# A change to a kernel

A Trainium2 kernel in Tile. Each change is traced through the code before it is run; then its result is given, and at the end why.

## The inputs

From the reference program:

~~~python
D_MODEL = 1024
BATCH = 1
SEQ = 1024
DEPTH = 2
GRID_W = 64
CTX_LEN = 256
N_HEADS_ATTN = 8
N_KV = 2
HEAD_DIM = 64
AXIS_DIM = HEAD_DIM // 2
ATTN_W = N_HEADS_ATTN * HEAD_DIM
KV_W = N_KV * HEAD_DIM
WINDOW = 128
QBLOCK = 128
ROPE_BASE = 10000.0
LRU_W = 512
LRU_BLOCKS = 8
LRU_BS = LRU_W // LRU_BLOCKS
CONV_W = 4
CONV_LEFT = 2
LRU_C = 8.0
MIX_IN = ATTN_W + 2 * KV_W + 2 * LRU_W
MIX_OUT = ATTN_W + LRU_W
RWKV_H = 16
RWKV_HD = D_MODEL // RWKV_H
DECAY_LORA = 64
ICLR_LORA = 64
GATE_LORA = 160
GN_EPS = 64e-5
N_EXPERTS = 16
EXPERT_FF = 1024
CAPACITY = 2
NORM_EPS = 1e-6
NEG_INF = -1e30
N_A_LAYERS = (DEPTH + 1) // 2
N_C_LAYERS = DEPTH // 2
kernel_name = 'hybrid_dit_swa_rglru_rwkv7_ecmoe'
~~~

The reference program's inputs, by name, type and shape:

~~~text
x: float32 [1, 1024, 1024]
c: float32 [1, 1024]
ctx: float32 [1, 256, 1024]
c_ctx: float32 [1024]
mod_w: float32 [2, 1024, 6144]
mod_b: float32 [2, 6144]
norm_mix: float32 [2, 1024]
norm_ffn: float32 [2, 1024]
router_w: float32 [2, 1024, 16]
exp_w1: float32 [2, 16, 1024, 1024]
exp_w3: float32 [2, 16, 1024, 1024]
exp_w2: float32 [2, 16, 1024, 1024]
mix_in: float32 [1, 1024, 1792]
mix_out: float32 [1, 1024, 1024]
attn_sink: float32 [1, 8]
lru_conv_w: float32 [1, 4, 512]
lru_conv_b: float32 [1, 512]
lru_wa: float32 [1, 2, 8, 64, 64]
lru_ba: float32 [1, 2, 512]
lru_wi: float32 [1, 2, 8, 64, 64]
lru_bi: float32 [1, 2, 512]
lru_lam: float32 [1, 2, 512]
rw_mu: float32 [1, 6, 1024]
rw_rkv: float32 [1, 3, 1024, 1024]
rw_w0: float32 [1, 2, 1024]
rw_w1: float32 [1, 2, 1024, 64]
rw_w2: float32 [1, 2, 64, 1024]
rw_a0: float32 [1, 2, 1024]
rw_a1: float32 [1, 2, 1024, 64]
rw_a2: float32 [1, 2, 64, 1024]
rw_g1: float32 [1, 1024, 160]
rw_g2: float32 [1, 160, 1024]
rw_kk: float32 [1, 1024]
rw_ka: float32 [1, 1024]
rw_rk: float32 [1, 16, 64]
rw_gn_g: float32 [1, 1024]
rw_gn_b: float32 [1, 1024]
rw_wo: float32 [1, 1024, 1024]
final_norm: float32 [1024]
~~~

## The kernel

This version passes the check below. Parts that the changes do not touch are left out, as marked.

~~~python
from contextlib import ExitStack
from itertools import chain
import numpy as np
import concourse.bass as bass
import concourse.tile as tile
from concourse import mybir
F = mybir.dt.float32
R = mybir.dt.float32r
I32 = mybir.dt.int32
U32 = mybir.dt.uint32
AF = mybir.ActivationFunctionType
ALU = mybir.AluOpType
AX = mybir.AxisListType
PSUM = bass.MemoryType.PSUM
DRAM = bass.MemoryType.DRAM
D = 1024
NLAT = 1024
NCTX = 256
NTOK = NCTX + NLAT
KT = D // 128
# ... lines 21 to 29 left out
    rows, at = ([], []), {}
    def put(g, key, name, idx, n):
        at[key] = g, len(rows[g])
# ... lines 33 to 55 left out
class Gen:
    def __init__(self, ctx, tc, A, out, scratch=None):
        self.ctx, self.tc, self.nc, self.A, self.out = ctx, tc, tc.nc, A, out
        self.cp = ctx.enter_context(tc.tile_pool(name="consts", bufs=1))
# ... lines 60 to 71 left out
        nc, A = self.nc, self.A
        self.ident = self.const("ident", [128, 128])
        nc.sync.dma_start(self.ident, A["ident"])
    def params(self):
        nc, A = self.nc, self.A
        self.pcol = [pool.tile([128, len(rows)], F, name="pcol") for pool, rows in zip((self.lp, self.cp), PROWS)]
        with self.tc.tile_pool(name="prm", bufs=2, side="right") as p, self.tc.tile_pool(name="prmp", bufs=1, space=PSUM) as pp:
# ... lines 79 to 102 left out
    def modulation_prep(self):
        nc, A, tc = self.nc, self.A, self.tc
        self.sT = self.lp.tile([128, 8, 32], F, name="sT")
        nc.gpsimd.memset(self.sT, 0.0)
        with tc.tile_pool(name="mprep", bufs=1, side="right") as p, tc.tile_pool(name="mprepp", bufs=1, space=PSUM) as pp:
            cs = p.tile([16, 128], F, name="cs")
# ... lines 109 to 117 left out
    def modulation(self, l, groups, p, wp, pp, bufs):
        nc, A = self.nc, self.A
        mrow = self.dram(f"m{l}", [2, 6, D])
        for g in groups:
# ... lines 122 to 133 left out
            rows = pt.rearrange("p (q j x) -> p j q x", q=4, j=4)
# ... lines 135 to 142 left out
            if g:
                cc = g - 1
# ... lines 145 to 154 left out
    def split(self, hi, lo, src, sub=None):
        nc = self.nc
        nc.scalar.activation(hi, src, AF.Copy)
        (sub or nc.vector).tensor_tensor(lo, src, hi.bitcast(F), op=ALU.subtract)
    def weights(self, wp, pieces, m=128, sub=None):
        nc = self.nc
        raw = wp.tile([128, KT, m], F, name="wraw", tag="wraw", bufs=2)
# ... lines 162 to 167 left out
    def proj(self, pp, w, x, chunks, m=128, tag="pj", bufs=6):
# ... lines 169 to 173 left out
        for a, b in chunks:
            ps = pp.tile([128, 512], F, name="pj", tag=tag, bufs=bufs)
            for k in range(kt):
                for n, (wt, xt) in enumerate(((whi, xhi), (whi, xlo), (wlo, xhi))):
# ... lines 178 to 183 stand in the diff
        ss = p.tile([128, 1], F, name="ss", tag=tag + "ss", bufs=2)
        nc.scalar.activation(junk, x, AF.Square, accum_out=ss)
        ms = p.tile([128, 1], F, name="ms", tag=tag + "ms", bufs=2)
        nc.vector.tensor_scalar(ms, ss, 1.0 / D, EPS, op0=ALU.mult, op1=ALU.add)
        rs = p.tile([128, 1], F, name="rs", tag=tag + "rs", bufs=2)
        nc.gpsimd.tensor_tensor(rs, ms, self.mhalf, op=ALU.pow)
        return rs
def start(g, hp, xhi, xlo):
    nc, tc, A = g.nc, g.tc, g.A
    def rows(t):
        return A["ctx"][0, 128 * t:128 * t + 128] if t < 2 else A["x"][0, 128 * t - 256:128 * t - 128]
    with ExitStack() as st:
        p = st.enter_context(tc.tile_pool(name="st", bufs=1))
        pp = st.enter_context(tc.tile_pool(name="stp", bufs=1, space=PSUM))
        xs = {}
        def load(t):
            xs[t] = p.tile([128, D], F, name="nx", tag="nx", bufs=5)
            nc.sync.dma_start(xs[t], rows(t))
        g.load_consts()
        g.modulation_prep()
        for t in range(5):
            load(t)
# ... lines 206 to 217 stand in the diff
        mp = st.enter_context(tc.tile_pool(name="mod0", bufs=1, side="right"))
        wp = st.enter_context(tc.tile_pool(name="modw0", bufs=5, side="right"))
        mod = g.modulation(0, (0,), mp, wp, pp, 2)
        for _ in range(KT):
            next(mod)
        g.params()
        for _ in mod:
            pass
        for a, b in ((0, 256), (256, 512), (512, 1024), (1024, 1280)):
            s = 1 if b <= NCTX else 0
            for i in range(KT):
                v = xT[:, i, a:b]
                nc.scalar.activation(xhi[:, i, a:b], v, AF.Identity, scale=g.mc(0, s, 1, i), bias=g.mc(0, s, 0, i))
                nc.vector.tensor_scalar(v, v, g.mc(0, s, 1, i), g.mc(0, s, 0, i), op0=ALU.mult, op1=ALU.add)
                (nc.gpsimd if i % 3 == 2 else nc.vector).tensor_tensor(xlo[:, i, a:b], v, xhi[:, i, a:b].bitcast(F), op=ALU.subtract)
def layer0(g):
    nc, tc, A = g.nc, g.tc, g.A
# ... lines 235 to 240 left out
    with tc.tile_pool(name="l0h", bufs=1) as hp:
# ... lines 242 to 245 left out
        with tc.tile_pool(name="w0", bufs=2, reuse_waits="tile") as wp, tc.tile_pool(name="l0w", bufs=2, reuse_waits="tile") as sp, tc.tile_pool(name="l0p", bufs=2, space=PSUM) as pp:
# ... lines 247 to 285 left out
class LruPrep:
    def __init__(self, g):
        nc, tc, A = g.nc, g.tc, g.A
        self.g = g
        def setup(sp):
            g.bdhi = g.bdp.tile([128, 16, 128], R, name="bdhi")
            g.bdlo = g.bdp.tile([128, 16, 128], R, name="bdlo")
            with tc.tile_pool(name="bd", bufs=1) as p:
# ... lines 294 to 357 left out
        nc.scalar.activation(av, r, AF.Exp, scale=g.sp4n[:, c:c + 1], bias=g.sp4n[:, c:c + 1])
        nc.scalar.activation(r, r, AF.Tanh, scale=g.sp4[:, c:c + 1], bias=g.sp4[:, c:c + 1])
# ... lines 360 to 366 left out
        nc.scalar.activation(r, r, AF.Sqrt, scale=0.25)
# ... lines 368 to 380 left out
def attention(g, fetch):
    nc, tc, A = g.nc, g.tc, g.A
# ... lines 383 to 385 left out
    with ExitStack() as stack, tc.tile_pool(name="att", bufs=1, reuse_waits="tile") as p, tc.tile_pool(name="atp", bufs=1, space=PSUM) as pp:
        late = [p.tile([128, 4, 640], F, name="P", tag="P", bufs=2)]
        late.append(p.tile([128, 4, 128], F, name="at", tag="at", bufs=2))
# ... lines 389 to 415 left out
        for t0 in range(0, 10, 4):
# ... lines 417 to 430 left out
            P = p.tile([128, 4, 640], F, name="P", tag="P", bufs=2)
# ... lines 432 to 471 left out
        wp = stack.enter_context(tc.tile_pool(name="modw", bufs=3, side="right"))
# ... lines 473 to 476 left out
            at = p.tile([128, 4, 128], F, name="at", tag="at", bufs=2)
# ... lines 478 to 484 left out
        for _ in steps:
# ... lines 486 to 488 left out
        self.g, self.p, self.pp = g, p, pp
        self.eps = p.tile([128, 1], F, name="gneps")
        g.nc.gpsimd.memset(self.eps, GN_EPS)
    def load(self, t0):
        g, nc, p = self.g, self.g.nc, self.p
        y, z = (p.tile([128, D], F, name=n, tag=n, bufs=2) for n in ("gny", "gnz"))
        for t, n in ((y, "y0"), (z, "y1")):
            nc.sync.dma_start(t, g.dram(n, [NLAT // 64, 64, 4, 2, 128]).rearrange("c t g i k -> (c t) (g i k)")[t0:t0 + 128])
        bo, gt = (p.tile([128, KT, 128], F, name=n, tag=n, bufs=2) for n in ("gnb", "gng"))
        for t, n in ((bo, "bon"), (gt, "gT")):
            nc.sync.dma_start(t, g.dram(n, [8, 128, NLAT])[:, :, t0:t0 + 128].rearrange("k p t -> p k t"))
        return y, z, bo, gt
# ... lines 501 to 521 left out
        nc.gpsimd.tensor_tensor(bo, bo, gt, op=ALU.mult)
        return bo
def out_weights(g, p, l, ks, wsrc, bufs=3):
# ... lines 525 to 539 left out
def mix_out(g, l, tp, wsrc, res_l, res_c, w=None):
    nc, tc, A = g.nc, g.tc, g.A
# ... lines 542 to 545 left out
    order = [(t, 0) for t in range(2, 10)] + ([(0, 1), (1, 1)] if l == 0 else [])
# ... lines 547 to 549 left out
    with tc.tile_pool(name="mo", bufs=1, reuse_waits="tile") as p, tc.tile_pool(name="mop", bufs=1, space=PSUM) as pp:
        gn = HeadNorm(g, p, pp) if l else None
        loaded, ready = {}, {}
        def load(n):
            if n >= len(order):
                return
            t, s = order[n]
            if l:
                parts = gn.load(128 * t - NCTX)
            else:
                parts = p.tile([128, KT, 128], F, name="ct", tag="ct", bufs=3)
                nc.sync.dma_start(parts, cat[:, :, 128 * t:128 * t + 128].rearrange("k p t -> p k t"))
            x = p.tile([128, D], F, name="x", tag="x", bufs=4)
            r0 = 128 * t - (NCTX if s == 0 else 0)
            nc.sync.dma_start(x, (res_l if s == 0 else res_c)[r0:r0 + 128])
            loaded[n] = parts, x
# ... lines 566 to 624 left out
            ls = p.tile([128, 128], F, name="ls", tag="ls", bufs=2)
# ... lines 626 to 666 left out
            xn = p.tile([128, D], F, name="xn", tag="xn", bufs=3)
# ... lines 668 to 688 left out
        rp = g.routep
# ... lines 690 to 725 left out
        nc, ident = self.g.nc, self.g.ident
# ... lines 727 to 733 left out
class Moe:
    def __init__(self, g, l, p, pp, route):
        self.g, self.nc, self.l, self.p, self.pp = g, g.nc, l, p, pp
        self.ctxt = len(route) > 1
# ... lines 738 to 753 left out
    def load(self, src, n, sub=None):
        nc, p = self.nc, self.p
        raw = p.tile([128, n, 2048 // n], F, name="raw", tag="raw", bufs=8 if self.ctxt else 12)
        nc.sync.dma_start(raw, src.rearrange("(k p) n -> p k n", p=128))
        hi = p.tile([128, n, 2048 // n], R, name="ehi", tag="ehi", bufs=3)
        lo = p.tile([128, n, 2048 // n], R, name="elo", tag="elo", bufs=3)
        self.g.split(hi, lo, raw, sub)
        return raw, hi, lo
# ... lines 762 to 765 left out
        return self.pp.tile([128, 512], F, name="tr", tag="tr", bufs=1 if self.ctxt else 2)
# ... lines 767 to 785 left out
    def gather(self, e):
# ... lines 787 to 793 left out
        xc = None
        if self.ctxt:
            cg = p.tile([32, D], F, name="cg", tag="cg", bufs=2)
            nc.gpsimd.indirect_dma_start(out=cg, out_offset=None, in_=self.hr[1], in_offset=IO(ap=self.route[1].idx[0:32, e:e + 1], axis=0))
            xc = p.tile([128, KT, 32], F, name="xc", tag="xc", bufs=2)
# ... lines 799 to 804 left out
        nc, p, pp, g = self.nc, self.p, self.pp, self.g
# ... lines 806 to 836 left out
    def run(self):
        nc, p, pp, g = self.nc, self.p, self.pp, self.g
# ... lines 839 to 841 left out
        nxt = self.gather(0)
        for e in range(NE):
            x, xc = nxt
            hT = [self.hidden(e, half, x, xc) for half in range(2)]
            if e + 1 < NE:
                nxt = self.gather(e + 1)
# ... lines 848 to 861 left out
            ys = p.tile([128, D], F, name="ys", tag="ys", bufs=2)
# ... lines 863 to 869 left out
def moe(g, l, route):
    with g.tc.tile_pool(name=f"moe{l}", bufs=1, reuse_waits="tile") as p, g.tc.tile_pool(name=f"moep{l}", bufs=1, space=PSUM) as pp:
        Moe(g, l, p, pp, route).run()
def w_rows0(A):
    W = A["mix_out"][0]
    def src(k):
        if k < 4:
            return [(slice(0, 64), W[64 * k:64 * k + 64]), (slice(64, 128), W[256 + 64 * k:320 + 64 * k])]
        return [(slice(0, 128), W[128 * k:128 * k + 128])]
    return src
C = 64
# ... lines 881 to 885 left out
class Proj1:
    def __init__(self, g):
        self.g, self.nc, self.tc, self.A = g, g.nc, g.tc, g.A
        self.hD = g.dram("h1T", [8, 128, NTOK])
        self.gT = g.dram("gT", [8, 128, NLAT])
        self.bon = g.dram("bon", [8, 128, NLAT])
        self.iAR = g.dram("iAR", [4, 128, 20, 4, 2 * C])
        self.iBK = g.dram("iBK", [4, 128, 20, 4, 2 * C])
        self.iV = g.dram("iV", [4, 128, 10, 4, 2 * C])
        g.gC = g.wkvp.tile([128, 20, 16], F, name="gC")
# ... lines 896 to 915 stand in the diff
                        continue
                    out, src = h[:, i, lo - a + 1:hi - a + 1], ps[:, lo - c0:hi - c0]
                    if i % 2:
# ... lines 919 to 924 stand in the diff
        self.bp = bp
        self.rst = bp.tile([128, 384], F, name="rst")
        nc.sync.dma_start(self.rst, A["rst"])
        self.bones = bp.tile([128, 128], F, name="bones")
        nc.sync.dma_start(self.bones, A["bones"])
        self.hsum = bp.tile([128, 8, 16], F, name="hsum")
# ... lines 931 to 943 stand in the diff
                nc.vector.tensor_scalar(t[:, 8 * k:8 * k + 8], g.pc(key, 0, 8), a, b, op0=ALU.mult, op1=ALU.add)
            return t
        self.zb = cols("zb", [(("w0", 0), 0.5, 0.0), (("w0", 1), 0.5, 0.0), (("a0", 0), 0.5, 0.0), (("a0", 1), 0.5, 0.0)])
        self.kac = cols("kac", [("rw_ka", 0.5, 0.0), ("rw_ka", -0.5, 1.0), ("rw_kk", -0.5, 0.0)])
        self.gm = [bp.tile([128, 6, C + 1], F, name=f"gm{k}") for k in range(2)]
        for t in self.gm:
            nc.gpsimd.memset(t[:, :, 0:1], 1.0)
        self.ngm = self.nw = 0
# ... lines 952 to 983 left out
        raw = self.bp.tile([128, KT, 128], F, name="wraw", tag="wraw", bufs=2)
# ... lines 985 to 997 left out
        ps = [pp.tile([128, 512], F, name="pj", tag="pj", bufs=4)[:, :b - a] for a, b in chunks]
# ... lines 999 to 1003 left out
    def lora_raw(self, p):
        out = []
        for n in ("rw_w1", "rw_a1"):
            w = p.tile([128, KT, 128], F, name="wraw", tag="wraw", bufs=2)
            for d in range(2):
                self.nc.sync.dma_start(w[:, :, 64 * d:64 * d + 64], self.A[n][0, d].rearrange("(k p) m -> p k m", p=128))
            out.append(w)
        return out
    def lora(self, pp, sp, hx, rel, raws):
        nc, bp = self.nc, self.bp
        self.tw, self.ta = ([bp.tile([128, 640], R, name=f"{n}{d}", tag=f"{n}{d}", bufs=1) for d in range(2)] for n in ("tw", "ta"))
        for j, w, out, fn in ((1, raws[0], self.tw, AF.Tanh), (4, raws[1], self.ta, AF.Copy)):
# ... lines 1016 to 1021 left out
            for q, (s, e) in enumerate(rel):
                t = sp.tile([128, 384], F, name="lt", tag="lt", bufs=2)[:, :e - s]
                nc.scalar.activation(t, ps[q], fn)
                for d in range(2):
                    own, oth = slice(64 * d, 64 * d + 64), slice(64 - 64 * d, 128 - 64 * d)
# ... lines 1027 to 1038 left out
        ps = [pp.tile([128, 512], F, name="pj", tag="pj", bufs=4)[:, :e - s] for s, e in lat]
# ... lines 1040 to 1049 left out
        self.gs = gs = sp.tile([128, 640], R, name="gs", tag="gs", bufs=1)
# ... lines 1051 to 1063 left out
        g, nc, A = self.g, self.nc, self.A
        gh, gl, gs = self.gh, self.gl, self.gs
# ... lines 1066 to 1086 left out
                    t = sp.tile([128, 384], F, name="gt", tag="gt", bufs=3)[:, :e - s]
# ... lines 1088 to 1112 left out
        nc, A = self.nc, self.A
# ... lines 1114 to 1123 left out
    def values(self, pp, sp, x, xr, a, s0, pcs, raws, last):
# ... lines 1125 to 1129 left out
        low = self.low_raw(sp, 1)
        wv, wr = (self.weights(w) for w in raws)
        raws = [self.rkv(2, 1), self.rkv(0, 1)]
        ps = self.project(pp, wv, x, rel)
# ... lines 1134 to 1139 left out
        for n, u in enumerate(units):
# ... lines 1141 to 1147 left out
            nxt = units[n + 1] if n < 15 else None
# ... lines 1149 to 1151 left out
            if nxt:
                nxt.scans()
            if i < 7:
                if q == 0:
                    ps = self.project(pp, wv, x, rel)
                    wr = self.weights(raws[1])
                    w2 = self.low_weights(sp, low)
                    if i < 6:
                        raws[1] = self.rkv(0, i + 2)
                        low = self.low_raw(sp, i + 2)
# ... lines 1162 to 1167 left out
            elif q == 0:
                last()
            u.bonus()
    def run(self):
        tc, nc = self.tc, self.nc
        xkD = self.g.dram("xk1", [KT, 128, 640])
        hD = self.g.dram("h1", [KT, 128, 641])
        def pool(name, side="left"):
# ... lines 1176 to 1182 stand in the diff
                s0 = max(a, NCTX) - a
                lat = [c for c in rel if c[0] >= s0]
                right = ExitStack()
                hp = right.enter_context(pool("l1h", "right"))
                h = hp.tile([128, KT, 642], F, name="h")
                xx = hp.tile([128, KT, 640], F, name="xx")
                hx = h, xx
                gx = ExitStack()
                def gate():
                    self.gp = gp = gx.enter_context(pool("l1g", "right"))
                    raws = self.gate_raw(gp)
                    yield
                    self.gate1(pp, sp, gp, hx, s0, lat, raws)
# ... lines 1196 to 1210 stand in the diff
                                pass
                            xk = self.mix_split(hx, 2, mp, "mv", sp)
                            for _ in norm:
# ... lines 1214 to 1216 left out
                        def steps():
                            for k in range(KT):
# ... lines 1219 to 1223 left out
                                if k % 2:
                                    yield
                            r2.close()
                            yield from gate()
                        ahead = [self.rkv(1, 0), self.rkv(1, 1)]
                    else:
                        def steps():
                            for k in range(KT):
                                nc.sync.dma_start(h[:, k, 0:641], hD[k])
                            low = self.lora_raw(sp)
# ... lines 1234 to 1243 left out
                with ExitStack() as xs:
                    self.gate2(pp, self.gp, a, lat)
                    gx.close()
                    raws = self.rkv(2, 0), self.rkv(0, 0)
                    xp = xs.enter_context(pool("l1x"))
# ... lines 1249 to 1251 left out
                    with pool("l1v", "right") as sp:
# ... lines 1253 to 1256 left out
                        if n == 0:
                            xk = []
                            for k in range(KT):
                                t = xp.tile([128, 640], F, name="xkt", tag="xkt", bufs=3)
                                nc.sync.dma_start(t, xkD[k])
                                xk.append(self.parts(mp, "mv", t, k))
class Unit:
    def __init__(self, P, pp, sp, i, q, s, e):
        self.P, self.g, self.nc, self.pp, self.sp, self.i, self.q = P, P.g, P.nc, pp, sp, i, q
        self.s, self.e, self.n, self.t0 = s, e, e - s, P.a + s - NCTX
        self.nch = self.n // C
# ... lines 1268 to 1273 stand in the diff
    def view(self, t, d):
        return (t if d == 0 else t[:, self.n - 1::-1]).rearrange("p (c t) -> p c t", t=C)
    def value(self, ps):
        nc = self.nc
        pg, un = self.at
        for d in range(2):
            vv = self.tile("vv", 2 - d, f"vv{d}")
            nc.scalar.copy(vv if d == 0 else vv[:, self.n - 1::-1], ps)
# ... lines 1282 to 1288 stand in the diff
    def rates(self, w2):
        nc, P, i, n = self.nc, self.P, self.i, self.n
        rb = self.pp.tile([128, 512], F, name="m", tag="m", bufs=2)[:, :n]
        nc.tensor.matmul(rb, P.hbc[:, i], P.rn[:, self.s:self.e], start=True, stop=True)
        self.nk = self.tile("nk")
        nc.vector.scalar_tensor_tensor(self.nk, rb, P.kac[:, 16 + i:17 + i], self.kt, op0=ALU.mult, op1=ALU.mult)
        self.th = []
        for m in range(4):
            src = (P.tw, P.ta)[m // 2][m % 2]
# ... lines 1298 to 1301 left out
            nc.scalar.activation(t, z, AF.Tanh, scale=0.5, bias=P.zb[:, 8 * m + i:8 * m + i + 1])
            self.th.append(t)
    def scans(self):
        nc, P, i, n = self.nc, self.P, self.i, self.n
        self.L, self.kd = [], []
        for d in range(2):
# ... lines 1308 to 1310 left out
            nc.vector.tensor_tensor_scan(L, P.rst[:, :n], sw if d == 0 else sw[:, n - 1::-1], 0.0, op0=ALU.mult, op1=ALU.add)
            self.L.append(L)
        for d in range(2):
# ... lines 1314 to 1317 left out
            self.kd.append(kd)
# ... lines 1319 to 1322 left out
    def decays(self):
        nc, P, nch = self.nc, self.P, self.nch
        for d in range(2):
            L = self.L[d]
            nc.scalar.activation(P.gm[d][:, :nch, 1:], L.rearrange("p (c t) -> p c t", t=C), AF.Exp, scale=-DECAY)
            nc.scalar.activation(L, L, AF.Exp, scale=DECAY)
            nc.gpsimd.tensor_copy(self.g.gC[:, self.cs[d], 2 * self.i + d], P.gm[d][:, :nch, C])
    def images(self):
        nc, P, nch = self.nc, self.P, self.nch
        pg, un = self.at
        for d in range(2):
            cs, gm = self.cs[d], P.gm[d]
            ig = self.L[d].rearrange("p (c t) -> p c t", t=C)
            ar = self.sp.tile([128, 6, 2 * C], F, name="ar", tag="ar", bufs=2)
            bk = self.sp.tile([128, 6, 2 * C], F, name="bk", tag="bk", bufs=2)
            nc.vector.scalar_tensor_tensor(ar[:, :nch, 0:C], gm[:, :nch, 0:C], 2.0, self.view(self.nk, d), op0=ALU.mult, op1=ALU.mult)
# ... lines 1339 to 1350 stand in the diff
        nc, P, g, i, n, ks = self.nc, self.P, self.g, self.i, self.n, self.ks
        nc.vector.scalar_tensor_tensor(ks, self.rt, g.pc("rw_rk", i), ks, op0=ALU.mult, op1=ALU.mult)
        bp = self.pp.tile([128, 512], F, name="m", tag="m", bufs=2)[:, :n]
        nc.tensor.matmul(bp, P.bones, ks, start=True, stop=True)
# ... lines 1355 to 1372 stand in the diff
                f(*a)
        else:
            f(*a)
    def __init__(self, g, p, pp):
        nc, A = g.nc, g.A
        self.g, self.p, self.pp = g, p, pp
        self.iAR = g.dram("iAR", [4, 128, 20, 4, 2 * C])
        self.iBK = g.dram("iBK", [4, 128, 20, 4, 2 * C])
# ... lines 1381 to 1394 stand in the diff
    def next(self, name):
        n = len(self.ring[name])
        t = self.ring[name][self.at[name] % n]
        if self.at[name] < n:
            (self.g.nc.vector, self.g.nc.gpsimd)[self.at[name] % 2].memset(t, 0.0)
        self.at[name] += 1
        return t
    def new_batch(self, groups):
        return dict(groups=groups, lab=self.p.tile([128, 32, C], F, name="lab", tag="lab", bufs=2), gr=[])
    def prep(self, b):
        g, nc, p, pp = self.g, self.g.nc, self.p, self.pp
        lab = b["lab"]
        k0 = len(b["gr"])
        pg, c0 = b["groups"][k0]
        ctxt = c0 < 4
        w = C if ctxt else 2 * C
        grs = []
        bk = p.tile([128, 2, 4, 2 * C], F, name="bk", tag="bk", bufs=self.NBK)
        src = self.iBK[pg, :, c0:c0 + 2].rearrange("p c u t -> p (c u) t")
        dst = bk.rearrange("p c u t -> p (c u) t")
# ... lines 1415 to 1417 left out
        for k in range(2):
            c = c0 + k
            ar = p.tile([128, 4, 4 * C], F, name="ar", tag="ar", bufs=self.NG)
            nc.gpsimd.memset(ar[64:128, :, 0:w], 0.0)
            nc.gpsimd.memset(ar[0:64, :, 2 * C:2 * C + w], 0.0)
# ... lines 1423 to 1454 stand in the diff
            grs[k]["bkt"] = bkt
        b["gr"] += grs
    def values(self, grs):
        g, nc, p, pp = self.g, self.g.nc, self.p, self.pp
        pg, c0 = grs[0]["pg"], grs[0]["c"]
        for gr in grs:
# ... lines 1461 to 1467 stand in the diff
            r = slice(64 * k, 64 * k + 64)
            nc.scalar.copy(grs[k]["sv"][64:128, :, 0:C], tp[r, :, 0:C])
            nc.scalar.copy(grs[k]["sv"][0:64, :, C:], tp[r, :, C:])
        if c0 == 0:
            nc.vector.memset(grs[0]["sv"][0:64, :, 0:C], 0.0)
            nc.vector.memset(grs[0]["sv"][64:128, :, C:], 0.0)
    def solve(self, b):
        nc, p, pp = self.g.nc, self.p, self.pp
        lab = b["lab"]
        dtb, db = self.next("dtb"), self.next("db")
        b["dtb"] = dtb
        lp = p.tile([128, 32, 32], F, name="lp", tag="lp", bufs=1)
        rp = p.tile([128, 32, 32], F, name="rp", tag="rp", bufs=1)
        for q in range(4):
            r = slice(32 * q, 32 * q + 32)
            o = 32 * (q % 2)
            nc.vector.transpose(lp[r], lab[r, :, o:o + 32].rearrange("p u t -> p t u"))
# ... lines 1485 to 1487 left out
        for k in range(31):
# ... lines 1489 to 1491 left out
            nc.vector.tensor_tensor(t, lp[:, k + 1:, k:k + 1].to_broadcast([128, n, w]), rp[:, k:k + 1, 0:w].to_broadcast([128, n, w]), op=ALU.mult)
            nc.vector.tensor_tensor(rp[:, k + 1:, 0:w], rp[:, k + 1:, 0:w], t, op=ALU.subtract)
        for q in (0, 2):
            r = slice(32 * q, 32 * q + 32)
            nc.vector.transpose(db[r, :, 16 * q:16 * q + 32].rearrange("p u s -> p s u"), rp[r].rearrange("p t s -> p s t"))
        for q in range(4):
# ... lines 1498 to 1512 stand in the diff
            nc.scalar.copy(dtb[64:96, us, 32:64], tp[32:64, :, 32:64])
# ... lines 1514 to 1520 stand in the diff
        X, U, S, Y = (ps[:, k] for k in range(4))
        for h, d in HD:
            u = 2 * i + d
            nc.tensor.matmul(X[R[h], C * d:C * d + C], ar[:, u, 2 * C * h:2 * C * h + C], sv[:, u, C * h:C * h + C], start=True, stop=True)
        xbd = self.next("xbd")
        nc.scalar.copy(xbd[R[0], :, 0:C], X[R[0]].rearrange("p (d v) -> p d v", d=2))
        nc.scalar.copy(xbd[R[1], :, C:], X[R[1]].rearrange("p (d v) -> p d v", d=2))
        for d in range(2):
            nc.tensor.matmul(U[R[d]], dtb[:, gr["lu"] + 2 * i + d], xbd[:, d], start=True, stop=True)
        if ys is not None:
            for h, d in HD:
                u = 2 * i + d
                nc.tensor.matmul(Y[R[d], C * h:C * h + C], ar[:, u, 2 * C * h + C:2 * C * h + 2 * C], sv[:, u, C * h:C * h + C], start=h == 0, stop=False)
        if nxt is not None:
            pgt = p.tile([128, 2, C], F, name="pg", tag="pg", bufs=3)
            for h in range(2):
                gc = g.gC[R[h], c, 4 * gr["pg"] + 2 * i:4 * gr["pg"] + 2 * i + 2, None]
                nc.gpsimd.tensor_tensor(pgt[R[h]], sv[R[h], us, C * h:C * h + C], gc.to_broadcast([64, 2, C]), op=ALU.mult)
        for h, d in HD:
            nc.scalar.copy(sv[R[h], 2 * i + d, C * h:C * h + C], U[R[d], C * h:C * h + C])
        if nxt is not None:
            for h, d in HD:
                u = 2 * i + d
                nc.tensor.matmul(S[R[h], C * d:C * d + C], bkt[:, u, C * h:C * h + C], sv[:, u, C * h:C * h + C], start=ys is None, stop=ys is None)
# ... lines 1545 to 1551 stand in the diff
        if ys is not None:
            nc.scalar.copy(ys[:, c % 2, i], Y)
    def finish(self, pg, ys, n):
        for d in range(2):
            y = self.g.dram(f"y{d}", [NLAT // C, C, 4, 2, 128])[:, :, pg]
            r = slice(64 * d, 64 * d + 64)
            for k in range(2):
# ... lines 1559 to 1582 stand in the diff
                self.hp(self.PRI, self.prep, bs[k])
                done += 1
# ... lines 1585 to 1593 stand in the diff
            nb = bs.get(k + 1)
            while vat < min(len(order), at + self.VA + 1):
                vk, vn = order[vat]
                if vn % 2 == 0:
                    self.hp(self.PRV, self.values, bs[vk]["gr"][vn:vn + 2])
                vat += 1
# ... lines 1600 to 1625 stand in the diff
    xl = g.dram("xl", [NLAT, D])
    with tc.tile_pool(name="fin", bufs=1) as p:
        fn = p.tile([128, D], F, name="fn")
        nc.sync.dma_start(fn, A["final_norm"].partition_broadcast(128))
        for t in range(8):
            x = p.tile([128, D], F, name="fx", tag="fx", bufs=4)
            nc.sync.dma_start(x, xl[128 * t:128 * t + 128])
            rs = g.rstd(p, x, "z")
            nc.vector.scalar_tensor_tensor(x, x, rs, fn, op0=ALU.mult, op1=ALU.mult)
            nc.sync.dma_start(g.out[0, 128 * t:128 * t + 128], x)
def hybrid(ctx, tc, A, out):
    g = Gen(ctx, tc, A, out)
    nc = tc.nc
    g.zero = g.const("zero", [128, 1])
    nc.gpsimd.memset(g.zero, 0.0)
    g.mhalf = g.const("mhalf", [128, 1])
    nc.gpsimd.memset(g.mhalf, -0.5)
    xl, xc = g.dram("xl", [NLAT, D]), g.dram("xc", [NCTX, D])
    def topk_pool(l):
        return tc.tile_pool(name=f"tk{l}", bufs=1, side="right")
    with ExitStack() as tk:
        with ExitStack() as st:
            with tc.tile_pool(name="layer0", bufs=1) as g.lp:
                layer0(g)
                tp = tk.enter_context(topk_pool(0))
                wp = st.enter_context(tc.tile_pool(name="mwa", bufs=1, side="right", reuse_waits="tile"))
# ... lines 1652 to 1658 left out
    with tc.tile_pool(name="wkvp", bufs=1) as g.wkvp:
        layer1_proj(g)
        layer1_wkv(g)
    with tc.tile_pool(name="route1", bufs=1) as g.routep:
# ... lines 1663 to 1666 left out
def shape_constants():
# ... lines 1668 to 1694 left out
    bo = np.kron(np.eye(2, dtype=np.float32), np.ones((64, 64), np.float32))
# ... lines 1696 to 1722 left out
~~~

## The check

Each version is built for the chip and then run in the instruction-level simulator with its race detector on. The run must end, and the outputs must be finite and agree with the reference within bounds. A version can fail by a data race, a semaphore race, a deadlock, NaN or inf, wrong values, a read of memory that it has not written, or a refusal by the build. The simulator fills memory that was never written with NaN and refuses most reads of bytes that still belong to an earlier tile. Tile gives a tile its slot at its first write; tiles of one tag take their slots in the order in which the code first writes them, while other ready work may be reordered; a deadlock over slots is found when the kernel is built. The race detector takes semaphore waits and drains, with what follows from them, as order. Queue order serves between TensorE's matmuls and transposes, except in the row-tile case below; on another engine it does not order a compute instruction's write after an earlier compute instruction's read, whatever the distance. It also counts as data races, when nothing orders them, two engines on one PSUM bank and 32-partition quadrant, reads included; two matmuls from different row tiles of one tiling mode into one bank and quadrant; and two Pool instructions in which different Q7 cores both read or both write the same 16 partitions, the cores being counted from each operand's start partition. A wait on an engine's compute instruction covers its earlier compute instructions. Most reads of SBUF or PSUM bytes last written under another tensor's name are refused, padding included.

## Change 1, to the kernel above

~~~diff
--- before.py
+++ after.py
@@ -178,6 +178,10 @@
                     nc.tensor.matmul(ps[:m, :b - a], wt[:, k, :m], xt[:, k, a:b], start=k == 0 and n == 0, stop=k == kt - 1 and n == 2)
             out.append(ps)
         return out
+    def scale(self, p, rs):
+        t = p.tile([128, 128], F, name="dg", tag="dg", bufs=2)
+        self.nc.vector.tensor_scalar(t, self.ident, rs, None, op0=ALU.mult)
+        return t
     def rstd(self, p, x, tag):
         nc = self.nc
         junk = p.tile([128, D], F, name="junk", tag="junk", bufs=1)
@@ -206,12 +210,11 @@
         xT = p.tile([128, KT, NTOK], F, name="xT")
         for t in range(10):
             x = xs.pop(t)
-            rs = g.rstd(p, x, "n")
-            nc.scalar.activation(x, x, AF.Copy, scale=rs)
+            rs = g.scale(p, g.rstd(p, x, "n"))
             for h in range(2):
                 ps = pp.tile([128, 512], F, name="nps", tag="nps", bufs=4)
                 for k in range(4):
-                    nc.tensor.transpose(ps[:, 128 * k:128 * k + 128], x[:, 512 * h + 128 * k:512 * h + 128 * k + 128], g.ident)
+                    nc.tensor.matmul(ps[:, 128 * k:128 * k + 128], x[:, 512 * h + 128 * k:512 * h + 128 * k + 128], rs, start=True, stop=True)
                 nc.vector.tensor_copy(xT[:, 4 * h:4 * h + 4, 128 * t:128 * t + 128], ps.rearrange("p (k t) -> p k t", t=128))
             if t < 5:
                 load(t + 5)
@@ -896,20 +899,25 @@
     def norm(self, p, pp):
         g, nc = self.g, self.nc
         xl, xc = g.dram("xl", [NLAT, D]), g.dram("xc", [NCTX, D])
+        rows = []
+        def load(t):
+            if t < 10:
+                rows.append(p.tile([128, D], F, name="nx", tag="nx", bufs=4))
+                nc.sync.dma_start(rows[t], xc[128 * t:128 * t + 128] if t < 2 else xl[128 * t - 256:128 * t - 128])
+        for t in range(4):
+            load(t)
+        yield
         for t0 in (0, 2, 4, 6, 8):
             xs = []
             for t in (t0, t0 + 1):
-                x = p.tile([128, D], F, name="nx", tag="nx", bufs=4)
-                nc.sync.dma_start(x, xc[128 * t:128 * t + 128] if t < 2 else xl[128 * t - 256:128 * t - 128])
-                rs = g.rstd(p, x, "n")
-                nc.scalar.activation(x, x, AF.Copy, scale=rs)
-                xs.append(x)
+                x = rows[t]
+                xs.append((x, g.scale(p, g.rstd(p, x, "n"))))
             c0 = 128 * t0
             s = 1 if t0 < 2 else 0
             for i in range(KT):
                 ps = pp.tile([128, 512], F, name="nps", tag="pj", bufs=4)[:, :256]
-                for j, xn in enumerate(xs):
-                    nc.tensor.transpose(ps[:, 128 * j:128 * j + 128], xn[:, 128 * i:128 * i + 128], g.ident)
+                for j, (x, rs) in enumerate(xs):
+                    nc.tensor.matmul(ps[:, 128 * j:128 * j + 128], x[:, 128 * i:128 * i + 128], rs, start=True, stop=True)
                 for h, a in zip(self.hs, (0, 640)):
                     lo, hi = max(c0, a - 1), min(c0 + 256, a + 641)
                     if lo >= hi:
@@ -919,6 +927,8 @@
                         nc.scalar.activation(out, src, AF.Identity, scale=g.mc(1, s, 1, i), bias=g.mc(1, s, 0, i))
                     else:
                         nc.vector.tensor_scalar(out, src, g.mc(1, s, 1, i), g.mc(1, s, 0, i), op0=ALU.mult, op1=ALU.add)
+            for t in (t0 + 4, t0 + 5):
+                load(t)
             yield
     def consts(self, bp):
         g, nc, A = self.g, self.nc, self.A
@@ -931,13 +941,10 @@
         nc.sync.dma_start(self.hsum, A["hsum"])
         self.hbc = bp.tile([128, 8, 128], R, name="hbc")
         self.rn = bp.tile([128, 640], R, name="rn")
-        with self.tc.tile_pool(name="l1c", bufs=1) as p:
-            t = p.tile([128, 8, 128], F, name="hbcf")
-            nc.sync.dma_start(t, A["hbc"])
-            nc.vector.tensor_copy(self.hbc, t)
-            z = p.tile([128, 640], F, name="zf")
-            nc.gpsimd.memset(z, 0.0)
-            nc.gpsimd.tensor_copy(self.rn, z)
+        t = bp.tile([128, KT, 128], F, name="hbcf", tag="wraw", bufs=2)
+        nc.sync.dma_start(t, A["hbc"])
+        nc.vector.tensor_copy(self.hbc, t)
+        nc.gpsimd.tensor_copy(self.rn, g.zero.to_broadcast([128, 640]))
         def cols(name, parts):
             t = bp.tile([128, 8 * len(parts)], F, name=name)
             for k, (key, a, b) in enumerate(parts):
@@ -1176,7 +1183,6 @@
             return tc.tile_pool(name=name, bufs=1, side=side, reuse_waits="tile")
         with ExitStack() as ms, tc.tile_pool(name="l1p", bufs=1, space=PSUM) as pp:
             bp = ms.enter_context(pool("l1b"))
-            self.consts(bp)
             mp = self.mp = ms.enter_context(pool("l1m"))
             for n, (a, b, pcs) in enumerate(HALVES):
                 rel = [(s - a, e - a) for s, e in pcs]
@@ -1196,15 +1202,18 @@
                     yield
                 with pool("l1k") as sp:
                     if n == 0:
-                        low = self.lora_raw(bp)
                         r2 = ExitStack()
                         h2p = r2.enter_context(pool("l1h2", "right"))
                         h2 = h2p.tile([128, KT, 642], F, name="h2")
                         self.hs = (h, h2)
                         with pool("l1n", "right") as p:
                             norm = self.norm(p, pp)
-                            for _ in range(3):
-                                next(norm)
+                            next(norm)
+                            self.consts(bp)
+                            next(norm)
+                            low = self.lora_raw(bp)
+                            next(norm)
+                            next(norm)
                             for k in range(KT):
                                 self.shifts(xx, h, a, b, k)
                             for _ in self.lora(pp, sp, hx, rel, low):
@@ -1268,6 +1277,7 @@
         self.lat = self.t0 >= 0
         self.cs = [slice(c, c + self.nch) for c in (chunk0(P.a + s, P.a + e, d) for d in range(2))]
         self.at = i // 2, 2 * (i % 2)
+        self.store = P.nc.sync.dma_start
         self.kt = P.kt[:, i, s:e]
     def tile(self, name, bufs=2, tag=None):
         return self.sp.tile([128, 384], F, name=name, tag=tag or name, bufs=bufs)[:, :self.n]
@@ -1282,7 +1292,7 @@
             if d == 0:
                 self.vv = vv
             c0 = self.cs[d].start // 2
-            nc.sync.dma_start(self.P.iV[pg, :, c0:c0 + self.n // 128, un + d], vv.rearrange("p (c t) -> p c t", t=128))
+            self.store(self.P.iV[pg, :, c0:c0 + self.n // 128, un + d], vv.rearrange("p (c t) -> p c t", t=128))
     def receptance(self, pr):
         self.rt = self.tile("rt")
         self.nc.scalar.copy(self.rt, pr)
@@ -1339,12 +1349,12 @@
             if self.lat:
                 ro = ar[:, :nch, C:] if d == 0 else ar[:, :nch, 2 * C - 1:C - 1:-1]
                 nc.vector.tensor_tensor(ro, gm[:, :nch, 1:], self.view(self.rt, d), op=ALU.mult)
-                nc.sync.dma_start(P.iAR[pg, :, cs, un + d], ar[:, :nch])
+                self.store(P.iAR[pg, :, cs, un + d], ar[:, :nch])
             else:
-                nc.sync.dma_start(P.iAR[pg, :, cs, un + d, 0:C], ar[:, :nch, 0:C])
+                self.store(P.iAR[pg, :, cs, un + d, 0:C], ar[:, :nch, 0:C])
             nc.vector.tensor_tensor(bk[:, :nch, 0:C], self.view(self.th[2 + d], d), ig, op=ALU.mult)
             nc.vector.tensor_tensor(bk[:, :nch, C:], self.view(self.kd[d], d), ig, op=ALU.mult)
-            nc.sync.dma_start(P.iBK[pg, :, cs, un + d], bk[:, :nch])
+            self.store(P.iBK[pg, :, cs, un + d], bk[:, :nch])
     def bonus(self):
         if not self.lat:
             return
@@ -1355,18 +1365,27 @@
         bo = self.tile("bo", 1)
         nc.vector.tensor_tensor(bo, bp, self.vv, op=ALU.mult)
         nc.scalar.activation(bo, bo, AF.Identity, bias=g.pc("rw_gn_b", i))
-        nc.sync.dma_start(P.bon[i][:, self.t0:self.t0 + n], bo)
+        self.store(P.bon[i][:, self.t0:self.t0 + n], bo)
 def layer1_proj(g):
     Proj1(g).run()
 class Wkv:
-    NG = 15
-    NBK = 2
-    NSV = 6
-    VA = 3
+    NG = 18
+    MG = 2
+    NYS = 2
+    NBK = 1
+    NSV = 5
+    NX = 4
+    NT = 2
+    NWB = 1
+    XB = 2
+    VA = 5
     SOLVE_AT = 8
     PRI = 0
     PRV = 0
-    PRS = 50
+    PRS = 0
+    PRJ = 0
+    J0 = 7
+    JOIN_AT = 8
     def hp(self, n, f, *a):
         if n:
             with self.g.tc.high_priority(offset=n):
@@ -1381,14 +1400,12 @@
         self.iV = g.dram("iV", [4, 128, 10, 4, 2 * C])
         self.mask = p.tile([128, 2, 2 * C], F, name="wmask")
         nc.sync.dma_start(self.mask, A["wmask"])
-        self.sctx = p.tile([128, 4, C], F, name="sctx")
         self.ring = {}
         self.at = {}
-        self.persist("lrb", [128, 4, 2 * C], self.NG)
-        self.persist("wb", [128, 8, C], 1)
+        self.persist("wb", [128, 8, C], self.NWB)
         self.persist("db", [128, 32, C], 1)
         self.persist("dtb", [128, 32, C], 2)
-        self.persist("xbd", [128, 2, 2 * C], 4)
+        self.persist("xbd", [128, 2, 2 * C], self.XB)
     def persist(self, name, shape, n):
         self.ring[name] = [self.p.tile(shape, F, name=f"{name}{k}") for k in range(n)]
         self.at[name] = 0
@@ -1423,32 +1440,29 @@
             for h in range(2):
                 r = slice(64 * h, 64 * h + 64)
                 nc.sync.dma_start(ar[r, :, 2 * C * h:2 * C * h + w], self.iAR[pg, r, c, :, 0:w])
-            lrb = None if ctxt else self.next("lrb")
+            lrb = None if ctxt else p.tile([128, 4, C], F, name="lrb", tag="lrb", bufs=self.NG)
             ls = slice(4 * (k0 + k), 4 * (k0 + k) + 4)
-            gp = pp.tile([128, 4, 256], F, name="G", tag="G", bufs=1)
+            gt, bufs, gw = ("XS", self.NX, w) if b["groups"][0] == (0, 0) else ("G", 1, 2 * C)
+            gp = pp.tile([128, 4, 2, gw], F, name="G", tag=gt, bufs=bufs)
             for u in range(4):
-                if ctxt:
-                    rhs = ar[:, u].rearrange("p (h x) -> p h x", h=2)[:, :, 0:C]
-                    nc.tensor.matmul(gp[:, u].rearrange("p (h x) -> p h x", h=2)[:, :, 0:C], bk[:, k, u], rhs, start=True, stop=True)
-                else:
-                    nc.tensor.matmul(gp[:, u], bk[:, k, u], ar[:, u], start=True, stop=True)
+                nc.tensor.matmul(gp[:, u, :, 0:w], bk[:, k, u], ar[:, u].rearrange("p (h x) -> p h x", h=2)[:, :, 0:w], start=True, stop=True)
             HH = [(h, slice(64 * h, 64 * h + 64), slice(64 - 64 * h, 128 - 64 * h), 2 * C * h) for h in range(2)]
             for h, own, oth, cc in HH:
-                nc.scalar.copy(lab[own, ls, :], gp[own, :, cc:cc + C])
+                nc.scalar.copy(lab[own, ls, :], gp[own, :, h, 0:C])
                 if not ctxt:
-                    nc.scalar.copy(lrb[own, :, C * h:C * h + C], gp[own, :, cc + C:cc + 2 * C])
+                    nc.scalar.copy(lrb[own], gp[own, :, h, C:])
             for h, own, oth, cc in HH:
-                o4, g4 = (t[oth, :, cc:cc + w].rearrange("p (i d) t -> p i d t", d=2) for t in (ar, gp))
+                o4, g4 = (t.rearrange("p (i d) t -> p i d t", d=2) for t in (ar[oth, :, cc:cc + w], gp[oth, :, h, 0:w]))
                 nc.vector.tensor_tensor(o4, g4, self.mask[oth, None, :, 0:w].to_broadcast([64, 2, 2, w]), op=ALU.mult)
             if not ctxt:
                 for h, own, oth, cc in HH:
-                    lb = lrb[own, :, C * h:C * h + C].rearrange("p (i d) t -> p i d t", d=2)
+                    lb = lrb[own].rearrange("p (i d) t -> p i d t", d=2)
                     nc.gpsimd.tensor_tensor(lb, lb, self.mask[own, None, :, C:].to_broadcast([64, 2, 2, C]), op=ALU.mult)
             grs.append(dict(pg=pg, c=c, ar=ar, lrb=lrb, lu=4 * (k0 + k)))
         nc.gpsimd.tensor_tensor(bk, bk, g.gC[:, c0:c0 + 2, 4 * pg:4 * pg + 4, None].to_broadcast([128, 2, 4, 2 * C]), op=ALU.mult)
         for k in range(2):
             bkt = p.tile([128, 4, 2 * C], F, name="bkt", tag="bkt", bufs=self.NG)
-            tp = pp.tile([128, 4, 128], F, name="T", tag="T", bufs=2)
+            tp = pp.tile([128, 4, 128], F, name="T", tag="T", bufs=self.NT)
             for u in range(4):
                 nc.tensor.transpose(tp[:, u], bk[:, k, u], g.ident)
             nc.scalar.copy(bkt, tp)
@@ -1461,7 +1475,7 @@
             gr["sv"] = p.tile([128, 4, 2 * C], F, name="sv", tag="sv", bufs=self.NSV)
         vt = p.tile([128, 4, 2 * C], F, name="vt", tag="vt", bufs=1)
         nc.sync.dma_start(vt, self.iV[pg, :, c0 // 2])
-        tp = pp.tile([128, 4, 128], F, name="T", tag="T", bufs=2)
+        tp = pp.tile([128, 4, 128], F, name="T", tag="T", bufs=self.NT)
         for u in range(4):
             nc.tensor.transpose(tp[:, u], vt[:, u], g.ident)
         for k in range(2):
@@ -1498,15 +1512,19 @@
             r = slice(32 * q, 32 * q + 32)
             o = 32 * (q % 2)
             nc.vector.transpose(dtb[r, :, o:o + 32].rearrange("p u t -> p t u"), rp[r])
+        b["db"] = db
+    def join(self, b):
+        nc, pp = self.g.nc, self.pp
+        lab, db, dtb = b["lab"], b["db"], b["dtb"]
         for u0 in range(0, 32, 8):
             us = slice(u0, u0 + 8)
-            tp = pp.tile([128, 8, C], F, name="T", tag="T", bufs=2)
+            tp = pp.tile([128, 8, C], F, name="T", tag="T", bufs=self.NT)
             for u in range(8):
                 nc.tensor.matmul(tp[0:64, u], lab[:, u0 + u], db[:, u0 + u], start=True, stop=True)
             wb = self.next("wb")
             nc.scalar.copy(wb[32:64, :, 0:32], tp[32:64, :, 0:32])
             nc.scalar.copy(wb[96:128, :, 32:64], tp[32:64, :, 32:64])
-            tp = pp.tile([128, 8, C], F, name="T", tag="T", bufs=2)
+            tp = pp.tile([128, 8, C], F, name="T", tag="T", bufs=self.NT)
             for u in range(8):
                 nc.tensor.matmul(tp[0:64, u], wb[:, u], dtb[:, u0 + u], start=True, stop=True)
             nc.scalar.copy(dtb[0:32, us, 32:64], tp[0:32, :, 32:64])
@@ -1514,7 +1532,7 @@
     def step(self, b, gr, i, nxt, ys):
         g, nc, p, pp = self.g, self.g.nc, self.p, self.pp
         ar, lrb, bkt, sv, c, dtb = gr["ar"], gr["lrb"], gr["bkt"], gr["sv"], gr["c"], b["dtb"]
-        ps = pp.tile([128, 4, 2 * C], F, name="XS", tag="XS", bufs=4)
+        ps = pp.tile([128, 4, 2 * C], F, name="XS", tag="XS", bufs=self.NX)
         HD = [(h, d) for h in range(2) for d in range(2)]
         R = [slice(0, 64), slice(64, 128)]
         us = slice(2 * i, 2 * i + 2)
@@ -1545,7 +1563,7 @@
         if ys is not None:
             for h, d in HD:
                 u = 2 * i + d
-                nc.tensor.matmul(Y[R[d], C * h:C * h + C], lrb[:, u, C * h:C * h + C], sv[:, u, C * h:C * h + C], start=False, stop=h == 1)
+                nc.tensor.matmul(Y[R[d], C * h:C * h + C], lrb[R[h], u], sv[R[h], u, C * h:C * h + C], start=False, stop=h == 1)
         if nxt is not None:
             for h in range(2):
                 nc.vector.tensor_tensor(nxt(R[h], C * h), S[R[h]].rearrange("p (d v) -> p d v", d=2), pgt[R[h]], op=ALU.add)
@@ -1559,24 +1577,15 @@
                 self.g.nc.sync.dma_start(y[n + k if d == 0 else NLAT // C - 1 - n - k], ys[r, k])
     def run(self):
         p, nc = self.p, self.g.nc
-        plan = []
-        for pp2 in range(2):
-            a = 2 * pp2
-            plan.append([(a, 0), (a, 1), (a + 1, 0), (a + 1, 1), (a, 2), (a, 3), (a + 1, 2), (a + 1, 3)])
-            for pg in (a, a + 1):
-                for c0 in (4, 12):
-                    plan.append([(pg, c0 + j) for j in range(8)])
-        order = []
-        for k, gs in enumerate(plan):
-            o = [0, 2, 1, 3, 4, 6, 5, 7] if gs[0][1] == 0 else list(range(8))
-            order += [(k, n) for n in o]
+        plan = [[(a + j % 4 // 2, c0 + 2 * (j // 4) + j % 2) for j in range(8)] for a in (0, 2) for c0 in range(0, 20, 4)]
+        order = [(k, n) for k in range(len(plan)) for n in (0, 2, 1, 3, 4, 6, 5, 7)]
+        ys = {}
         bs = {}
         pre = [(k, n) for k in range(len(plan)) for n in range(0, 8, 2)]
-        done = solved = vat = 0
-        ys = None
+        done = solved = joined = vat = 0
         def ahead(at, wait):
-            nonlocal done, solved
-            while done < len(pre) and 2 * done + 2 <= at + self.NG:
+            nonlocal done, solved, joined
+            while done < len(pre) and 2 * done + self.MG <= at + self.NG:
                 k, n = pre[done]
                 if n == 0:
                     bs[k] = self.new_batch(plan[k])
@@ -1585,9 +1594,15 @@
                 if done == 4:
                     self.solve(bs[0])
                     solved = 1
+                if done == self.J0:
+                    self.join(bs[0])
+                    joined = 1
             while solved < done // 4 and at >= 8 * (solved - 1) + wait:
                 self.hp(self.PRS, self.solve, bs[solved])
                 solved += 1
+            while joined < solved and at >= 8 * (joined - 1) + self.JOIN_AT:
+                self.hp(self.PRJ, self.join, bs[joined])
+                joined += 1
         for at, (k, n) in enumerate(order):
             ahead(at, self.SOLVE_AT)
             b = bs[k]
@@ -1600,26 +1615,18 @@
             gr = b["gr"][n]
             pg, c = gr["pg"], gr["c"]
             if c >= 4 and c % 2 == 0:
-                ys = p.tile([128, 2, 2, 128], F, name="ys", tag="ys", bufs=2)
-            if c == 4 and pg % 2:
-                for h in range(2):
-                    r = slice(64 * h, 64 * h + 64)
-                    nc.vector.tensor_copy(gr["sv"][r, :, C * h:C * h + C], self.sctx[r])
-            if c == 3 and pg % 2:
-                to = (self.sctx, False)
-            elif c == 19:
-                to = None
-            else:
-                to = ([x for bb in (b, nb) if bb for x in bb["gr"] if (x["pg"], x["c"]) == (pg, c + 1)][0]["sv"], True)
+                ys[pg] = p.tile([128, 2, 2, 128], F, name="ys", tag="ys", bufs=self.NYS)
+            to = None
+            if c < 19:
+                to = [x for bb in (b, nb) if bb for x in bb["gr"] if (x["pg"], x["c"]) == (pg, c + 1)][0]["sv"]
             for i in range(2):
                 us = slice(2 * i, 2 * i + 2)
-                nxt = to and ((lambda r, o, t=to[0], us=us: t[r, us, o:o + C]) if to[1] else (lambda r, o, t=to[0], us=us: t[r, us]))
-                self.step(b, gr, i, nxt, ys if c >= 4 else None)
+                self.step(b, gr, i, to and (lambda r, o, us=us: to[r, us, o:o + C]), ys[pg] if c >= 4 else None)
             if c >= 4 and c % 2:
-                self.finish(pg, ys, c - 5)
+                self.finish(pg, ys[pg], c - 5)
 def layer1_wkv(g):
     nc, tc, A = g.nc, g.tc, g.A
-    with tc.tile_pool(name="wkv", bufs=1) as p, tc.tile_pool(name="wkvq", bufs=1, space=PSUM) as pp:
+    with tc.tile_pool(name="wkv", bufs=1, reuse_waits="tile") as p, tc.tile_pool(name="wkvq", bufs=1, space=PSUM, reuse_waits="tile") as pp:
         Wkv(g, p, pp).run()
 def final_norm(g):
     nc, tc, A = g.nc, g.tc, g.A
~~~

### Trace

1. The hunks, in order.
 - `Gen.scale` is new: tag "dg", 2 bufs, [128,128], `ident * rs` on VectorE.
 - `start`: the scaling and transpose become a matmul of `x` by diag(rs).
 - `Proj1.norm`: rows prefetched in tag "nx" (4 bufs), one extra yield, same diag matmul.
 - `consts`: `hbcf` moves to tag "wraw" of `bp`; `rn` is filled from `g.zero`; `consts` and `lora_raw` are called between `next(norm)` calls.
 - `Unit`: `self.store` names `sync.dma_start`.
 - `Wkv` constants: NG 18, MG 2, NBK 1, NSV 5, XB 2, VA 5, J0 7, JOIN_AT 8.
 - `prep`: `lrb` becomes a rotating [128,4,64] tile; `gp` is tag "XS" for the batch starting (0,0), else "G" with 1 buf.
 - `solve` is split into `solve` and `join`; tag "T" keeps 2 slots.
 - `step`: the Y matmul contracts over `R[h]` only.
 - `run`: new plan, `ys` per pg, `sctx` gone. The wkv pools take `reuse_waits="tile"`.

2. Diag matmul. `matmul(out, x_slice, rs)` gives x_slice.T @ diag(rs), so column t is scaled by rs[t], as the old transpose of the scaled row. `ident` is loaded and both operands are fp32 SBUF. One [128,512] fp32 tile is one bank, and each matmul is start and stop on its own columns with nothing accumulated later. The value holds.

3. `norm` prefetch. Rows 0 to 3 fill the 4 slots. After t0=0, rows 4 and 5 take the slots of rows 0 and 1, whose readers precede. The last trip calls `load(10)` and `load(11)`, closed by `if t < 10`. Two diags per trip fit "dg" with 2 bufs. Four `next` calls now equal the former three trips of data: one preload plus t0=0,2,4, columns 0 to 767, covering the first half's 641.

4. `consts`. `hbcf` is [128,8,128], the shape of "wraw". `lora_raw(bp)` then takes two "wraw" tiles; the first fits beside `hbcf`, the second waits for the copy to `hbc`, which depends on nothing later. `g.zero` is memset in `hybrid` before the call. Nothing printed in `norm` reads `bp`.

5. Space in wkv. `ar` is 4 KiB each: +12 KiB. `bkt` is 2 KiB each: +6. `lrb` goes from 15x2 to 18x1: -12. `bk` -4, `sv` -2, `xbd` -2, `sctx` -1. Net -3 KiB. PSUM: G has 4*2*128*4 = 4 KiB, 2 banks; XS 4; T 2; eight in all. The XS-tagged `gp` has gw = 64, 2 KiB, one bank. Space closes.

6. Plan. Batch 0 is (0,0),(0,1),(1,0),(1,1),(0,2),(0,3),(1,2),(1,3); batch 3 starts at (0,12). Every next chunk lies in the same or the next batch. Two `ys`, one per pg, match NYS = 2. Values close.

7. Slots of `ar`. At at=0, `2*done + 2 <= 18` runs done = 0..8, so 18 groups. At at=2 it admits groups 18 and 19, which need two freed slots, while order is 0,2,1,3: groups 0 and 2 are stepped at positions 0 and 1, earlier in the code, and group 1 only at position 2, later in the code. Does that lock? Step 1 writes XS, pg and xbd tiles, none of which queues behind that prep; its `sv` and group 4's come from `values` at at=0. The step can run and frees its own slot.

8. Slots of `sv`. At at=0 values cover groups 0..7 with 5 slots; group 5 waits for step 0, group 6 for step 2. Position 2 (group 1) needs only sv 4, the fifth slot. Position 3 needs sv 6, and two releases exist by then. At at=7 groups 12,13 hold one T slot until position 8's step, which needs `join(1)`; the other T slot serves it. This closes.

9. Slots of `lab`, 2 bufs. Batch 2 opens at done=8 within at=0. It needs `lab(0)`, last read in `join(bs[0])`, called when done reaches `J0` = 7, earlier in code. Closed. Batch 3 opens at done=12: `2*12 + 2 = 26 <= at + 18` first holds at at=8. Its `lab(3)` needs the slot of `lab(1)`, since `lab(2)` is pending. The last reader of `lab(1)` is `join(bs[1])`. That is called when `at >= 8*(1-1)+8` = 8, after the `while done` loop in the same `ahead(8)`. So the prep of groups 24,25 stands before `solve(1)` and `join(1)`. With NG = 15 the same prep came at at=11, after the solve at 8.

10. Can `join(1)` overtake that prep? The prep for k=0 writes `gp` (tag "G", bufs 1), and `nc.scalar.copy(lab[own, ls, :], gp[own, :, h, 0:C])` is the first write of `lab(3)`, so it waits for the slot. Until it has read `gp`, the single G slot stays held, so k=1's `gp` matmuls wait. `nc.gpsimd.tensor_tensor(bk, bk, ...)` overwrites `bk` in place and must follow those matmuls' reads of `bk[:, 1, u]`. Then `nc.tensor.transpose(tp[:, u], bk[:, k, u], g.ident)` is the first write of the prep's T tiles. `join(1)` needs T tiles later in the code, and tiles of one tag are first written in code order. The cycle is: lab(3) slot, join(1), T order, transposes, bk scaling, second gp, G slot, copy into lab(3).

11. Is there an exit? `PRI`, `PRS` and `PRJ` are 0, so `hp` adds no priority. Batch 3's first group is (0,12), so `gt` is "G" with one slot, not "XS". `solve(1)` can run, since it uses no T, but it does not release `lab(1)`: `matmul(tp[0:64, u], lab[:, u0 + u], ...)` in `join` still reads it. A second free T slot does not help, because it is the order within the tag that holds `join(1)` back. No exit appears.

12. Y matmul. `lrb[R[h], u], sv[R[h], ...]` contracts over 64 rows at partition 0 for h=0 and at 64 for h=1, both into `Y[R[d]]`: one bank, the same quadrants for the same d. The neighbours in the queue are the four Y matmuls themselves. When `nxt` exists, the S matmuls have already waited for all the `sv` copies, so no wait falls between h=0 and h=1. The Trainium skill's PSUM page says different row tiles may not access one bank at the same time and software must order them. Queue order does not serve there, so this is a data race as well, but only once the program runs.

13. Weighing. The lab/G/T cycle rests on printed lines and holds on every schedule that keeps the tag order. It is met at build, before any simulated instruction. The row-tile race on Y is also firm but comes later, in simulation. The forecast is a slot deadlock, with the race behind it.

Verdict before the run: it deadlocks (chance of passing: 6 in 100).

### Result

The version deadlocked.

~~~text
DeadlockException: Deadlock detected!
Tile ar_21540 (needed by I-21541, InstMemset from kernel.py::1438) is waiting for a slot of tag 'ar' (without tag= or offset=, a tile's tag is its name) of pool 'wkv' (bufs=18); all of that tag's slots are held by ar_20152, ar_20171, ar_20209, ar_20228, ar_20266, ar_20285, ar_20412, ar_20431, ar_20470, ar_20489, ar_20673, ar_20692, ar_20831, ar_20850, ar_20989, ar_21008, ar_21148, ar_21167.
Tile rp_23179 (needed by I-23184, InstMemset from kernel.py::1500) is waiting for a slot of tag 'rp' (without tag= or offset=, a tile's tag is its name) of pool 'wkv' (bufs=1); all of that tag's slots are held by rp_22197.
Tile pg_21518 (needed by I-21519, InstTensorTensor from kernel.py::1556) is waiting for a slot of tag 'pg' (without tag= or offset=, a tile's tag is its name) of pool 'wkv' (bufs=3); all of that tag's slots are held by pg_21424, pg_21455, pg_21487.
Tile sv_21087 (needed by I-21097, InstTensorCopy from kernel.py::1483) is waiting for a slot of tag 'sv' (without tag= or offset=, a tile's tag is its name) of pool 'wkv' (bufs=5); all of that tag's slots are held by sv_20770, sv_20771, sv_20884, sv_20885, sv_21086.
Tile bk_21536 (needed by I-21537, InstDMACopy from kernel.py::1432) is waiting for a slot of tag 'bk' (without tag= or offset=, a tile's tag is its name) of pool 'wkv' (bufs=1); all of that tag's slots are held by bk_21144.
Tile vt_21663 (needed by I-21664, InstDMACopy from kernel.py::1477) is waiting for a slot of tag 'vt' (without tag= or offset=, a tile's tag is its name) of pool 'wkv' (bufs=1); all of that tag's slots are held by vt_21399.
Tile G_21173 (needed by I-21174, InstMatmult from kernel.py::1448) is waiting for a slot of tag 'G' (without tag= or offset=, a tile's tag is its name) of pool 'wkvq' (bufs=1); all of that tag's slots are held by G_21154.
[cut]
~~~

## Trying a fix

Steps 9 and 10 found it. `G_21173` waits for `G_21154`, the pair of `bk_21144`; the 18 held `ar` tiles are groups 8 to 25, so that pair opens batch 3 before `join(1)`. The cut message prints no `lab` line. Step 12's row-tile race on Y is mended too.

~~~diff
--- before.py
+++ after.py
@@ -1549,5 +1549,5 @@
             for h, d in HD:
                 u = 2 * i + d
-                nc.tensor.matmul(Y[R[d], C * h:C * h + C], ar[:, u, 2 * C * h + C:2 * C * h + 2 * C], sv[:, u, C * h:C * h + C], start=h == 0, stop=False)
+                nc.tensor.matmul(Y[R[h], C * d:C * d + C], ar[:, u, 2 * C * h + C:2 * C * h + 2 * C], sv[:, u, C * h:C * h + C], start=d == 0, stop=False)
         if nxt is not None:
             pgt = p.tile([128, 2, C], F, name="pg", tag="pg", bufs=3)
@@ -1564,5 +1564,5 @@
             for h, d in HD:
                 u = 2 * i + d
-                nc.tensor.matmul(Y[R[d], C * h:C * h + C], lrb[R[h], u], sv[R[h], u, C * h:C * h + C], start=False, stop=h == 1)
+                nc.tensor.matmul(Y[R[h], C * d:C * d + C], lrb[R[h], u], sv[R[h], u, C * h:C * h + C], start=False, stop=d == 1)
         if nxt is not None:
             for h in range(2):
@@ -1573,7 +1573,8 @@
         for d in range(2):
             y = self.g.dram(f"y{d}", [NLAT // C, C, 4, 2, 128])[:, :, pg]
-            r = slice(64 * d, 64 * d + 64)
-            for k in range(2):
-                self.g.nc.sync.dma_start(y[n + k if d == 0 else NLAT // C - 1 - n - k], ys[r, k])
+            for h in range(2):
+                r = slice(64 * h, 64 * h + 64)
+                for k in range(2):
+                    self.g.nc.sync.dma_start(y[n + k if d == 0 else NLAT // C - 1 - n - k, :, :, C * h:C * h + C], ys[r, k, :, C * d:C * d + C])
     def run(self):
         p, nc = self.p, self.g.nc
@@ -1586,4 +1587,10 @@
         def ahead(at, wait):
             nonlocal done, solved, joined
+            while solved < done // 4 and at >= 8 * (solved - 1) + wait:
+                self.hp(self.PRS, self.solve, bs[solved])
+                solved += 1
+            while joined < solved and at >= 8 * (joined - 1) + self.JOIN_AT:
+                self.hp(self.PRJ, self.join, bs[joined])
+                joined += 1
             while done < len(pre) and 2 * done + self.MG <= at + self.NG:
                 k, n = pre[done]
@@ -1598,10 +1605,4 @@
                     self.join(bs[0])
                     joined = 1
-            while solved < done // 4 and at >= 8 * (solved - 1) + wait:
-                self.hp(self.PRS, self.solve, bs[solved])
-                solved += 1
-            while joined < solved and at >= 8 * (joined - 1) + self.JOIN_AT:
-                self.hp(self.PRJ, self.join, bs[joined])
-                joined += 1
         for at, (k, n) in enumerate(order):
             ahead(at, self.SOLVE_AT)
~~~

At 8, `join(1)` now precedes the prep of groups 24 and 25, and each later batch repeats this. One T slot suffices while values(12,13) holds the other. Y keeps head h on `R[h]`, so row tiles 0 and 64 write different quadrants; `start=d == 0` clears each half once, and `finish` restores the stored layout. Space is unchanged. The risks are another hidden slot cycle or race, and the accuracy of the diagonal matmuls. Chance of passing: 71 in 100.

The patched version passed the check.

The run bears out that the slot cycle is gone; the patched version was not run on a chip. The patch cures the fault. Tile T writes of prep 24/25 now follow `join(1)`, which gives up only their earlier place, and `finish` issues eight copies instead of four. By the same count `MG` = 4 would delay that prep to at = 10, after `join(1)` at 8; that version was not run. No run tested the Y hunks alone, so that race is not proven.

## Why change 1 failed

Tiles of one tag are first written in code order, so the last reader of a `lab` tile must not need a `T` tile that comes after those of the prep waiting for that `lab` slot. The rule is Tile's, and it is applied when the kernel is built.

Before the change NG = 15 protected these lines: the prep that opens batch 3 came at at = 11, after the solve at 8, which then contained the join.

For Y the rule is that queue order does not serve between different row tiles of one tiling mode in one bank and quadrant. Before the change both `lrb` matmuls contracted over all 128 rows, so there was one row tile.

On a chip. The build stops while the instructions are being ordered, so no program exists and nothing reaches a chip.

The trace in hindsight. Steps 9 and 10 decided it, and they hold: at = 8 for the batch 3 prep, 11 with NG = 15. Step 8's account of groups 12 and 13 also fits, with sv_21087 waiting on five held `sv` tiles. Step 3 has one slip that does not touch the cause: the trip t0 = 6 calls `load(10)` and `load(11)`, and the last trip, t0 = 8, calls `load(12)` and `load(13)`; `if t < 10` closes all four. No step on the cause needed a left-out line.

Step 12's row-tile race on `Y` was never reported by a run, since the failing version stopped at the build. The patched version mends it along with the cycle, so its pass does not show whether the check would have reported the race.

To carry over. When a ring of prefetched work is deepened or a release is moved into a later call, compute for each tag with a limited number of slots the trip that opens the next tile and the trip that emits the last reader of the tile it replaces. Where the opener is emitted first, in an earlier trip or earlier in the same call, check whether the last reader needs a tile of a tag whose earlier tiles wait for the opener.
